# A change to a kernel

A Trainium2 kernel in raw Bass. Each change is traced through the code before it is run; then its result is given, and at the end why.

## The inputs

From the reference program:

~~~python
D_MODEL = 1024
BATCH = 1
SEQ = 256
DEPTH = 2
GRID_W = 64
HEAD_DIM = 128
ATTN_WIDTH = D_MODEL
N_HEADS = ATTN_WIDTH // HEAD_DIM
N_KV_HEADS = 2
GROUP = N_HEADS // N_KV_HEADS
KV_WIDTH = N_KV_HEADS * HEAD_DIM
Q_BLOCK = 128
ROPE_THETA = 10000.0
ROPE_HALF = HEAD_DIM // 2
POOL_WINDOWS = (2, 4, 8, 16)
N_POOL_GROUPS = 4
POOL_WIDTH = D_MODEL // 2
POOL_GROUP_DIM = POOL_WIDTH // N_POOL_GROUPS
IN_COLS = ATTN_WIDTH + 2 * KV_WIDTH + POOL_WIDTH + 2 * D_MODEL
N_PEER_HEADS = 8
PEER_QUERY_DIM = 512
SUBKEY_DIM = PEER_QUERY_DIM // 2
N_KEYS = 128
N_EXPERTS = N_KEYS * N_KEYS
PEER_TOPK = 16
TOKEN_BLOCK = 128
N_ADA = 6
EPS = 1e-6
DEPTH_2 = 4
N_MIXERS = 3
HEAD_DIM_2 = 64
ROT_DIM = HEAD_DIM_2 // 4
ROPE_THETA_2 = 500000.0
NORM_EPS = 1e-6
D_FF = 4 * D_MODEL
DIFF_HEADS = D_MODEL // (2 * HEAD_DIM_2)
DIFF_QK_WIDTH = DIFF_HEADS * 2 * HEAD_DIM_2
DIFF_V_DIM = 2 * HEAD_DIM_2
DIFF_IN = 2 * DIFF_QK_WIDTH + DIFF_HEADS * DIFF_V_DIM
DENSE_Q_BLOCK = 128
MOBA_TOPK = 3
def setup_inputs(seed=0):
    out = dict(first_inputs(seed))
    for name, value in second_inputs(seed + 1).items():
        if name != "x":
            out[name + "_2"] = value
    return out
def setup_inputs(seed=0):
    import zlib
    import numpy as np
    out = dict(_drawn_inputs(seed))
    spreads = {}
    factors = {'q_norm_w': 8.0,
     'k_norm_w': 8.0,
     'pool_scale': 2.972,
     'mlp_norm_g_2': 3.204,
     'diff_lam_q2_2': 4.059,
     'diff_subln_g_2': 3.852,
     'swa_b_in_2': 25.668,
     'swa_sinks_2': 18.377,
     'final_norm_g_2': 7.86}
    for name, (base, spread) in spreads.items():
        noise = np.random.default_rng([zlib.crc32(name.encode()), seed]).standard_normal(out[name].shape)
        drawn = base * np.exp(spread * noise) if base else spread * noise
        out[name] = __import__('jax').numpy.asarray(drawn.astype(out[name].dtype))
    for name, factor in factors.items():
        out[name] = (out[name] * factor).astype(out[name].dtype)
    return out
~~~

## The kernel

This version passes the check below. Parts that the changes do not touch are left out, as marked.

~~~python
from contextlib import ExitStack
import concourse.bass as bass
import numpy as np
from concourse import mybir
F32 = mybir.dt.float32
F32R = mybir.dt.float32r
I32 = mybir.dt.int32
U32 = mybir.dt.uint32
ALU = mybir.AluOpType
ACT = mybir.ActivationFunctionType
AX = mybir.AxisListType.X
P = 128
D = 1024
S = 256
NT = S // P
KC = D // P
UC = 512
RING = 4
RING2 = 2
NPC = 4
DEPTH = 2
EPS = 1e-6
N_ADA = 6
HD1 = 128
NQ1, NKV1 = 8, 2
NPG = 4
PH = 8
NKEY = 128
NEXP = NKEY * NKEY
TOPK = 16
GB = 8
# ... lines 32 to 39 stand in the diff
D_FF = 4096
SWA_IN = 1280
IN_UNITS = [(n * UC, UC) for n in range(6)]
SWA_UNITS = [(D, 256), (0, UC), (UC, 256), (UC + 256, 256)]
POOL_WINDOWS = (2, 4, 8, 16)
CONSTS = [("ident", 128), ("cos", 128), ("sin", 128), ("zero", 512), ("causal", 512),
          ("band", 512), ("pool", 2048), ("inv", 8), ("iota", 16),
          ("m32", 128), ("g16", 16), ("m8", 128)]
COFF = {}
CW = 0
for _n, _w in CONSTS:
    COFF[_n] = (CW, CW + _w)
    CW += _w
CRES = COFF["m8"][0]
def const_table():
    t = np.zeros((P, CW), np.float32)
    def put(name, a):
        lo, hi = COFF[name]
        t[:, lo:hi] = a.reshape(P, hi - lo)
    put("ident", np.eye(P, dtype=np.float32))
    tok = np.arange(S)
    inv1 = (1.0 / (np.float32(10000.0) ** (np.arange(0, 64, 2, dtype=np.float32) / np.float32(64)))).astype(np.float32)
    ang = np.stack([(tok // 64).astype(np.float32)[:, None] * inv1,
                    (tok % 64).astype(np.float32)[:, None] * inv1], 1)
    for name, f in (("cos", np.cos), ("sin", np.sin)):
        a = f(ang.astype(np.float64)).astype(np.float32).reshape(NT, P, 64)
# ... lines 66 to 160 left out
def program(nc, T, out):
    with ExitStack() as ctx:
# ... lines 163 to 183 left out
        vbuf = sb("vbuf", [P, GB, D])
# ... lines 185 to 202 left out
        vals = sb("vals", [P, 2, TOPK])
        idxu = sb("idxu", [P, 2, TOPK], U32)
        idxf = sb("idxf", [P, 2, TOPK])
        posu = sb("posu", [P, 3, TOPK], U32)
        posfl = sb("posfl", [P, 4, TOPK])
        base_f = sb("base_f", [P, 1])
        tops = sb("tops", [P, 4, TOPK])
        nmx = sb("nmx", [P, 4, 1])
        smax = sb("score_max", [P, 2, NT])
        eidx = sb("eidx", [P, 4, TOPK], U32)
        hdot = sb("hdot", [P, 4, TOPK])
        gel = sb("gel", [P, 4, TOPK])
        eg = sb("eg", [P, 4, TOPK])
        ers = sb("ers", [P, 4, 2])
        actw = sb("actw", [P, 4, TOPK])
# ... lines 218 to 232 left out
        wst = rowb[:, 0, :].rearrange("p (b g c) -> p b g c", b=2, g=TOPK)
# ... lines 234 to 238 left out
        eidxT = small[:, 3 * P:3 * P + 4 * TOPK].bitcast(U32).rearrange("p (b n) -> p b n", b=4)
# ... lines 240 to 264 left out
        def idx_at(cb):
            return psS[:, 0, 32 * (cb % 2):32 * (cb % 2) + TOPK]
# ... lines 267 to 305 left out
        s_wide = sem("wide_params_loaded")
# ... lines 307 to 309 left out
        mix_ld = [sem(f"next_mix_slot_loaded{i}") for i in range(2)]
        s_par = sem("params_loaded")
        s_poolw = sem("pool_weights_loaded")
        ld = [sem(f"ring_slot_loaded{i}") for i in range(RING)]
        x_ready = sem("x_ready")
        n_sq = sem("norm_squares")
        n_rec = sem("norm_reciprocal")
        n_rstd = sem("norm_rstd")
# ... lines 318 to 348 left out
        sk_ld = [sem(f"sub_keys_loaded{i}") for i in range(2)]
# ... lines 350 to 356 left out
        u_ld = [sem(f"u_rows_landed{i}") for i in range(GB)]
        v_ld = [sem(f"v_set_landed{i}") for i in range(NSET)]
# ... lines 359 to 373 left out
        xr_ready = sem("token_rows_in_psum")
        h_ready = sem("expert_dots_ready")
        gate_ready = sem("router_exp_ready")
        gelu_ready = sem("gelu_ready")
        rl_done = sem("relu_done")
        a_done = sem("mlp_act_ready")
        hi_ready = sem("piece_high_ready")
        lo_ready = sem("piece_low_ready")
        pc_used = sem("piece_used")
        xh_ready = sem("xT_high_ready")
        xf_ready = sem("first_xT_ready")
        xl_ready = sem("first_xT_low_ready")
        lo3_ready = sem("last_piece_low_ready")
        hd_sq = sem("head_squares_summed")
        gate_read = sem("first_gate_rows_read")
        sq_done = sem("relu_squared")
        ahi_done = sem("act_high_ready")
        lam_e = sem("lambda_exponents")
        lam_x = sem("lambda_exps")
        rope_arg = sem("rope_args_ready")
        rope_cs = sem("rope_tables_ready")
        dchain = sem("dve_step")
        achain = sem("act_step")
        pchain = sem("pool_step")
        s_out = sem("output_stored")
# ... lines 399 to 405 stand in the diff
                   merged_ready, x0_ready, rec0_ready, rstd0_ready, ps0_done, ps0_used, sk_done, sk_used, q_done, q_used, ps_done, ps_used,
                   idx_ready, u_free, v_free, h_ready, xr_ready, gate_ready, gelu_ready,
                   s_m8, ri_ready, it_done, it_used, rw_ready, wt_done, wst_ready,
                   rl_done, a_done, hi_ready, lo_ready, pc_used, xh_ready, xf_ready, xl_ready, lo3_ready, hd_sq, gate_read,
                   achain]]
        def wait_loop(eng, s, value, alone=False):
            eng.wait_ge(s, value)
            if alone and not isinstance(value, int):
                eng.sem_inc(waits_met, 1)
        def layer_end(eng, l):
            eng.sem_inc(arrive, 1)
            wait_loop(eng, go, l + 1)
        block = ctx.enter_context(nc.Block())
        @block.sync
        def _(sp):
            def unit(u, src, *free):
                slot, _ = UNIT_AT[u]
                if free:
                    sp.wait_ge(*free)
                    if free[0] is lo_ready:
                        sp.wait_ge(lo3_ready, free[1] // 3)
                sp.dma_start((raw_unit(slot) if u[0] == "in" or u in FIRST_ADA else ring[:, slot, :, :].rearrange("p k n -> p (k n)"))
                             .rearrange("p (k n) -> p k n", k=KC), src).then_inc(ld[slot], 16)
            def cols_of(w, lo, n):
                return w.rearrange("(k p) n -> p k n", p=P)[:, :, lo:lo + n]
# ... lines 431 to 443 left out
            for l in range(DEPTH):
                sp.dma_start(prow[0:48, :], T["ada_b"][l].rearrange("(r j) -> r j", j=P)).then_inc(s_par, 16)
                sp.dma_start(prow[48:56, :], T["norm_mix_w"][l].rearrange("(r j) -> r j", j=P)).then_inc(s_par, 16)
                sp.dma_start(prow[56:64, :], T["norm_ffn_w"][l].rearrange("(r j) -> r j", j=P)).then_inc(s_par, 16)
                sp.dma_start(prow[64:72, :], T["c"].rearrange("a (r j) -> (a r) j", j=P)).then_inc(s_par, 16)
                sp.dma_start(prow[72:76, :], T["pool_scale"][l].rearrange("(r j) -> r j", j=P)).then_inc(s_par, 16)
# ... lines 450 to 460 left out
                sp.dma_start(wrow[:, 0, :], T["q_norm_w"][l].rearrange("(a d) -> a d", a=1).to_broadcast([P, HD1])).then_inc(s_wide, 16)
                sp.dma_start(wrow[:, 1, :], T["k_norm_w"][l].rearrange("(a d) -> a d", a=1).to_broadcast([P, HD1])).then_inc(s_wide, 16)
                sp.dma_start(mixw[:, :, :], T["pool_mix_w"][l].rearrange("g c d -> c g d")).then_inc(s_wide, 16)
# ... lines 464 to 467 left out
                for g in range(2):
                    lo = (3 * g + 2) * D
                    sp.dma_start(rowb[:, g, :], T["ada_b"][l][lo:lo + D].rearrange("(a d) -> a d", a=1).to_broadcast([P, D])).then_inc(s_wide, 16)
# ... lines 471 to 483 left out
                sp.dma_start(poolw, T["w_pool_o"][l].rearrange("(k p) n -> p k n", p=P)).then_inc(s_poolw, 16)
                unit(("w", 0), cols_of(T["w_out"][l], 0, UC), lin_done, 8)
                unit(("w", 1), cols_of(T["w_out"][l], UC, UC))
                def query_load(h, j, first):
# ... lines 488 to 491 left out
                    sp.dma_start(ring[:, j, :, :], cols_of(T["w_query"][l], h * UC, UC)
                                 if isinstance(h, int) else
                                 T["w_query"][l].rearrange("(k p) (h n) -> h p k n", p=P, n=UC)[h]).then_inc(ld[j], 16)
                def keys_load(h, j, first):
                    if not first:
                        wait_loop(sp, sk_done, h - 1)
                    sp.dma_start((pr if first else skn)[:, j, :, :], T["sub_keys"][l].rearrange("h q n d -> h n q d")[h]).then_inc(sk_ld[j], 16)
                def mix_load(n, *free):
                    sp.wait_ge(*free)
                    for t in range(2):
                        sp.dma_start(mix_at[n % 2][t], cols_of(T["ada_w"][1 - l], n * UC, UC)[:, 4 * t:4 * t + 4, :]).then_inc(mix_ld[n % 2], 16)
# ... lines 503 to 515 left out
                with sp.Fori(1, PH // 2) as hp:
                    for j in range(2):
                        query_load(2 * hp + j, j, False)
                        keys_load(2 * hp + j, j, False)
                sp.wait_ge(v_free, NSET * 2 * PH)
                sp.dma_start(ring[:, 0, :, :], cols_of(T["w_in"][l + 1] if l + 1 < DEPTH else T["diff_w_in_2"][0], 0, UC)).then_inc(in0_ld, 16)
                if l + 1 == DEPTH:
                    sp.wait_ge(xr_ready, 2 * PH)
                    sp.dma_start(expert_gain, T["final_norm_w"].rearrange("(a d) -> a d", a=1).to_broadcast([P, D])).then_inc(s_fin, 16)
                wait_loop(sp, arrive, 4 * l + 4, alone=True)
                for group in cleared:
# ... lines 527 to 531 left out
            for i, m in enumerate(MIXERS2):
# ... lines 533 to 541 left out
                def unit2(src, kc=KC, cols=UC):
# ... lines 543 to 546 left out
                    sp.dma_start(dst.rearrange("p (k n) -> p k n", k=kc), src).then_inc(ld[slot], 16)
# ... lines 548 to 563 left out
                with sp.Fori(0, 3) as r:
                    for k, src in enumerate((down[2 * r], up[2 * r + 2], down[2 * r + 1], up[2 * r + 3])):
# ... lines 566 to 568 left out
                        sp.dma_start(dst.rearrange("p (k n) -> p k n", k=KC if k % 2 else 4), src).then_inc(ld[at], 16)
# ... lines 570 to 577 left out
        def _(pe):
# ... lines 579 to 737 left out
            with pe.Fori(0, DEPTH) as l:
                C = Counts()
                pe.wait_ge(s_par, 80)
# ... lines 741 to 750 left out
                for n in range(8):
# ... lines 752 to 762 left out
                    if n == 5:
                        pe.wait_ge(pl_cp, 1)
                        pe.wait_ge(s_wide, 80)
# ... lines 766 to 796 left out
                for n in range(2):
                    slot, landed = UNIT_AT["o", n]
                    pe.wait_ge(ld[slot], landed)
# ... lines 800 to 825 left out
                def out_columns(u):
                    slot, landed = UNIT_AT["w", u]
                    pe.wait_ge(ld[slot], landed)
# ... lines 829 to 852 left out
                pe.wait_ge(s_poolw, 16)
# ... lines 854 to 866 left out
                def query_keys(h, j):
                    wait_loop(pe, sk_ld[j], 16 if isinstance(h, int) and h < 2 else (h - j) * 8 + 16)
                    if not (isinstance(h, int) and h == 0):
                        wait_loop(pe, ps_used, h)
                        wait_loop(pe, q_used, 2 * h)
                        wait_loop(pe, sk_used, h)
                    for q in range(2):
                        for c in range(2):
                            mm = pe.transpose(psS[:, 1, (2 * q + c) * NKEY:(2 * q + c + 1) * NKEY],
                                              (pr if isinstance(h, int) and h < 2 else skn)[:, j, q, c * P:(c + 1) * P], ident)
                    mm.then_inc(sk_done, 1)
                    wait_loop(pe, ld[j], (h - j) * 8 + 16 * (QBASE[j] + 1))
# ... lines 879 to 890 left out
                    wait_loop(pe, q_used, 2 * h + 2)
                    for t in range(NT):
                        for q in range(2):
                            for c in range(2):
                                mm = pe.matmul(psS[:, 1, (2 * t + q) * NKEY:(2 * t + q + 1) * NKEY],
                                               qTx[:, 2 * q + c, t * P:(t + 1) * P], skT[:, 2 * q + c, :],
                                               start=(c == 0), stop=(c == 1))
                    mm.then_inc(ps_done, 1)
                def indices_by_pair(c, cb):
                    wait_loop(pe, ri_ready, c + 1)
                    if isinstance(c, int) and c == 1:
                        pe.wait_ge(it_used, 1)
                    pe.matmul(idx_at(cb), rep_i[:, cb % 2, :], cst("g16"), start=True, stop=True,
                              skip_group_check=True).then_inc(it_done, 1)
                def weights_by_pair(h, j, t, ahead=True):
                    cb = NT * j + t
                    c = (h - j) * 2 + cb
                    wait_loop(pe, rw_ready, c + 1)
                    if ahead or cb < 3:
                        wait_loop(pe, it_used, c + 2)
                    pe.matmul(w_at(cb), rep_w, cst("g16"), start=True, stop=True, skip_group_check=True).then_inc(wt_done, 1)
                def expert_sum(h, j, t, ahead=True, asked=False, last=False):
                    cb = NT * j + t
                    c = (h - j) * 2 + cb
                    wait_loop(pe, wst_ready, c + 1)
# ... lines 916 to 922 stand in the diff
                                               vrow(SETROWS * s + b)[:, half * 512:(half + 1) * 512], start=False, stop=last and s == NSET - 1,
                                               skip_group_check=True)
                        if not last or t == 0:
                            mm.then_inc(v_free, 1)
                        elif s == NSET - 1:
                            mm.then_inc(last_sum, 1)
                        if asked and s < 2:
                            query_rows(h + 2, j, 2 * s)
                            query_rows(h + 2, j, 2 * s + 1)
                            if s == 1:
                                key_scores(h + 2)
                normed_rows(0, lambda g: psT[:, g, :])
                query_keys(0, 0)
                pe.wait_ge(sk_used, 1)
                pe.wait_ge(tr_used, tr1 + 4)
                first_query(0)
                tr2 = C.tr
                merged_rows(1)
                first_scores(0)
                pe.wait_ge(lin_used, lin0 + 5)
                rows_back(0)
                pe.wait_ge(lin_used, lin0 + 6)
                half_linear(2, 1, xT, KC, out_columns(0), copied_from(tr2))
                half_linear(3, 1, xT, KC, out_columns(1))
                pe.wait_ge(lin_done, lin0 + 8)
                pe.sem_inc(v_free, NSET - 1)
                indices_by_pair(0, 0)
                pe.wait_ge(tr_used, C.tr)
                normed_rows(1, lambda g: lin[:, g, :])
                C.norm += 1
                pe.wait_ge(ps0_used, 1)
                pe.wait_ge(tr_used, C.tr)
                first_query(1)
                rows_back(1)
                first_scores(1)
                query_keys(1, 1)
                pe.wait_ge(sk_done, 2)
                pe.sem_inc(v_free, 1)
                for part in range(4):
                    query_rows(1, 1, part)
                key_scores(1)
                pe.wait_ge(tr_used, C.tr)
                pe.wait_ge(lin_used, C.lin)
# ... lines 966 to 978 stand in the diff
                        expert_sum(PH - 2 + j, j, t, ahead=(j == 0), last=(j == 1))
                layer_end(pe, l)
            C = Counts(RING2)
            C.slot[0] = -1
            pe.wait_ge(s_rows, 96)
            pe.transpose(psT[:, 0, 0:80], rows2[0:80, :], ident[0:80, 0:80]).then_inc(p_tr, 1)
            pe.wait_ge(p_col, 1)
            def row_groups(C, first, used=None):
                if used is None:
                    pe.wait_ge(x_ready, 1)
                else:
                    pe.wait_ge(lin_used, used)
                for k in range(2 * first, 2 * first + 4, 2):
                    tr_group(C, [x[:, t, (k + b) * P:(k + b + 1) * P] for b in range(2) for t in range(NT)])
            def linear2(cols, tr0=None, between=None):
                for p in range(NPC):
                    if tr0 is not None:
                        pe.wait_ge(tr_used, tr0 + p + 1)
                    linear_piece(cols, p)
                    if between is not None:
                        between(p)
            def linear_piece(cols, p):
                pair = 2 * (C.lin % 2)
                if p == 0 and C.lin >= 2:
                    pe.wait_ge(lin_used, C.lin - 1)
# ... lines 1004 to 1015 left out
            for i, m in enumerate(MIXERS2):
# ... lines 1017 to 1136 left out
                with pe.Fori(0, 3) as r:
# ... lines 1138 to 1146 left out
        def _(act):
# ... lines 1148 to 1152 left out
            def norm(C, layer=None):
                if C.x:
                    act.wait_ge(x_ready, C.x)
# ... lines 1156 to 1158 left out
                for t in range(NT):
                    if t:
                        act.wait_ge(n_sq, 2 * n + 1)
                    elif n:
                        act.wait_ge(n_rstd, n)
                    if layer is not None:
                        wait_loop(act, x_done, 2 * layer + (t + 1), alone=True)
                    act.activation(tokb[:, 0, :], x[:, t, :], ACT.Square, accum_out=st[:, t:t + 1]).then_inc(n_sq, 1)
                act.wait_ge(n_rec, n + 1)
                act.activation(st[:, 4:6], st[:, 2:4], ACT.Sqrt).then_inc(n_rstd, 1)
# ... lines 1169 to 1209 left out
            with act.Fori(0, DEPTH) as l:
# ... lines 1211 to 1213 left out
                def first_high(n, p):
# ... lines 1215 to 1217 left out
                    elif p == 0:
                        act.wait_ge(ld[slot], landed)
# ... lines 1220 to 1260 left out
                def norm_row(t, ready, rec, rstd):
                    act.wait_ge(*ready)
                    act.activation(tokb[:, t, :], x[:, t, :], ACT.Square, accum_out=st[:, t:t + 1]).then_inc(n_sq, 1)
# ... lines 1264 to 1270 left out
                def query_copies(h):
                    wait_loop(act, sk_done, h + 1)
                    act.activation(skT.rearrange("p a k -> p (a k)"), psS[:, 1, :], ACT.Copy).then_inc(sk_used, 1)
                    for half in range(2):
                        wait_loop(act, q_done, 2 * h + half + 1)
                        lo = 2 - 2 * half
                        act.activation(qTx[:, lo:lo + 2, :].rearrange("p a s -> p (a s)"), psS[:, 1, :], ACT.Copy).then_inc(q_used, 1)
                def token_rows(t):
                    act.activation(x_row, tokb[:, t, :], ACT.Copy).then_inc(xr_ready, 1)
                def gate_exp(h, j, t):
                    cb = NT * j + t
                    wait_loop(act, idx_ready, (h - j) * 2 + cb + 1)
                    act.activation(eg[:, cb, :], tops[:, cb, :], ACT.Exp, bias=nmx[:, cb, :],
                                   accum_out=ers[:, cb, 0:1]).then_inc(gate_ready, 1)
                def hidden_gelu(h, j, t):
                    cb = NT * j + t
                    wait_loop(act, h_ready, ((h - j) * 2 + cb) * 16 + 16)
                    act.activation(gel[:, cb, :], hdot[:, cb, :], ACT.Gelu).then_inc(gelu_ready, 1)
                act.wait_ge(sk_done, 1)
                act.activation(skT.rearrange("p a k -> p (a k)"), psS[:, 1, :], ACT.Copy).then_inc(sk_used, 1)
                act.wait_ge(merged_ready, 4)
                first_query_copy(0)
                act.wait_ge(tr_used, 4 + 5 + 4 + 8)
                token_rows(0)
                norm_row(1, (x_ready, 1), (n_rec, 2), n_rstd)
                C.norm += 1
                C.xn += 2
                C.x += 1
# ... lines 1299 to 1313 stand in the diff
                    gate_exp(PH - 2 + j, j, 1)
                    hidden_gelu(PH - 2 + j, j, 1)
                    if j == 0:
                        token_rows(0)
                        gate_exp(PH - 1, 1, 0)
                wait_loop(act, rope_arg, l + 1)
                act.activation(cs2[:, :, :, :].rearrange("p a t f -> p (a t f)"), ang[:, 4:6, :, :].rearrange("p a t f -> p (a t f)"), ACT.Sin).then_inc(rope_cs, 1)
                layer_end(act, l)
            C = Counts(RING2)
            C.slot[0] = -1
            norm(C, DEPTH)
            C.x = 1
            def row_squares(C):
                act.wait_ge(x_ready, C.x)
                n = C.norm
                for t in range(NT):
                    if t:
                        act.wait_ge(n_sq, 2 * n + 1)
                    act.activation(tokb[:, 0, :], x[:, t, :], ACT.Square, accum_out=st[:, t:t + 1]).then_inc(n_sq, 1)
                C.norm += 1
            def row_rstd(C, i):
                act.wait_ge(n_rec, C.norm)
                act.activation(st[:, 4:6], st[:, 2:4], ACT.Sqrt).then_inc(n_rstd, 1)
                act.wait_ge(n_rstd, i + 2)
            def high_at(slot, landed, q0, kind, w, first=False, pieces=range(NPC)):
                if pieces[0] == 0:
                    wait_loop(act, *((in0_ld, 16 * DEPTH + 16) if isinstance(landed, int) and landed == 0 else (ld[slot], landed)))
# ... lines 1341 to 1367 left out
            for i, m in enumerate(MIXERS2):
# ... lines 1369 to 1434 left out
                with act.Fori(0, 3) as r:
# ... lines 1436 to 1454 left out
            act.wait_ge(x_ready, C.x)
# ... lines 1456 to 1458 left out
        def _(dve):
# ... lines 1460 to 1467 left out
            def restart_chain():
                dve.sem_clear(dchain)
                chain[0] = 0
            def norm(C, gain_row=None):
                n = C.norm
                dve.wait_ge(n_sq, 2 * n + 2)
                link(dve.tensor_scalar(st[:, 2:4], st[:, 0:2], 1.0 / D, EPS, ALU.mult, ALU.add))
                link(dve.reciprocal(st[:, 2:4], st[:, 2:4]))
                dve.sem_inc(n_rec, 1)
                dve.wait_ge(n_rstd, n + 1)
# ... lines 1478 to 1486 left out
            def row_stats(C):
                dve.wait_ge(n_sq, 2 * C.norm + 2)
                link(dve.tensor_scalar(st[:, 2:4], st[:, 0:2], 1.0 / D, EPS, ALU.mult, ALU.add))
                link(dve.reciprocal(st[:, 2:4], st[:, 2:4]))
                dve.sem_inc(n_rec, 1)
# ... lines 1492 to 1509 left out
            def residual_unit(C, gates, n):
# ... lines 1511 to 1519 left out
                if n == 1:
                    dve.wait_ge(lin_used, C.lin)
                    dve.sem_inc(x_ready, 1)
# ... lines 1523 to 1532 left out
            def residual_half(C, n, ready, row_scale=None):
# ... lines 1534 to 1544 left out
                if n == 1:
                    dve.wait_ge(lin_used, C.lin)
                    dve.sem_inc(x_ready, 1)
# ... lines 1548 to 1673 left out
            def ada_unit(n, half=None):
# ... lines 1675 to 1677 left out
                if half != 1:
                    dve.wait_ge(ld[slot], landed)
# ... lines 1680 to 1682 left out
            def next_mix_unit(n, half=None):
                q = SUM_AT["mix", n]
                if half != 1:
                    dve.wait_ge(mix_ld[n % 2], 32 * (n // 2 + 1))
# ... lines 1687 to 1713 left out
            with dve.Fori(0, DEPTH) as l:
                C = Counts()
                restart_chain()
# ... lines 1717 to 1747 left out
                dve.wait_ge(s_wide, 80)
# ... lines 1749 to 1815 left out
                def residual_row(t, u):
# ... lines 1817 to 1821 left out
                    if u == 1:
                        dve.wait_ge(lin_used, C.lin)
                        dve.sem_inc(x_ready if t else x0_ready, 1)
                def norm_row(t):
                    dve.wait_ge(n_sq, 2 + t + 1)
                    link(dve.tensor_scalar(st[:, 2 + t:3 + t], st[:, t:t + 1], 1.0 / D, EPS, ALU.mult, ALU.add))
                    link(dve.reciprocal(st[:, 2 + t:3 + t], st[:, 2 + t:3 + t]))
                    dve.sem_inc(n_rec if t else rec0_ready, 1)
                    dve.wait_ge(*((n_rstd, 2) if t else (rstd0_ready, 1)))
# ... lines 1831 to 1859 left out
                merge(0, 1)
                gate_row(1, 0, psS[:, 1, :])
                ada_unit(11, 0)
                row_columns(0, psT_bank)
                merge(1, 0)
                ada_unit(11, 1)
                next_mix_unit(3, 0)
                residual_row(0, 0)
                next_mix_unit(3, 1)
                gate_row(1, 1, psS[:, 1, :])
                residual_row(0, 1)
                norm_row(0)
                scaled_columns(0, psT_bank)
                merge(1, 1)
                row_columns(1, psT_bank)
                dve.wait_ge(s_ada, len(SUMS))
                link(dve.tensor_copy(mix_sums[:, :], psS[:, 0, 256:256 + 4 * NMIX]))
                dve.sem_inc(u_free, GB)
                def top16(src, work, n, v, iu):
                    link(dve.max(v[:, 0:8], src))
                    link(dve.max_index(iu[:, 0:8], v[:, 0:8], src))
                    link(dve.match_replace(work, v[:, 0:8], src, -3e38))
                    link(dve.max(v[:, 8:16], work))
                    link(dve.max_index(iu[:, 8:16], v[:, 8:16], work))
                def topk(h, j, t):
                    for part in range(4):
# ... lines 1886 to 1892 stand in the diff
                        dve.sem_inc(ps_used if t else ps0_used, 1)
                    elif t == 0 and part == 0:
                        wait_loop(dve, ps_done, h + 1)
                        link(dve.tensor_copy(topb[:, :, 0, :], psS[:, 1, :].rearrange("p (a n) -> p a n", n=NKEY)))
                        dve.sem_inc(ps_used, 1)
                    if part < 2:
                        q = part
                        top16(topb[:, 2 * t + q, 0, :], topb[:, 2 * t + q, 1, :], NKEY, vals[:, q, :], idxu[:, q, :])
                        return
                    grid = [P, TOPK, TOPK]
                    def down(a):
                        return a.rearrange("p (a b) -> p a b", b=1).to_broadcast(grid)
                    def along(a):
                        return a.rearrange("p (a b) -> p a b", a=1).to_broadcast(grid)
                    def m(q):
                        return sc2[:, q, :].rearrange("p (a b) -> p a b", a=TOPK)
                    if part == 2:
                        link(dve.tensor_copy(idxf[:, :, :], idxu[:, :, :]))
                        link(dve.tensor_tensor(m(0), down(vals[:, 0, :]), along(vals[:, 1, :]), ALU.add))
                        if not (isinstance(h, int) and h < 2):
                            wait_loop(dve, v_free, h * 8 + (4 * t - 8), alone=True)
                        top16(sc2[:, 0, :], sc2[:, 1, :], 256, tops[:, cb, :], posu[:, 0, :])
                        link(dve.tensor_scalar(nmx[:, cb, :], tops[:, cb, 0:1], -1.0, None, ALU.mult))
                        return
                    link(dve.tensor_scalar(posu[:, 1, :], posu[:, 0, :], 4, None, ALU.logical_shift_right))
                    link(dve.tensor_scalar(posu[:, 2, :], posu[:, 0, :], 15, None, ALU.bitwise_and))
                    link(dve.tensor_copy(posfl[:, 0:2, :], posu[:, 1:3, :]))
                    for q in range(2):
                        link(dve.tensor_tensor(m(2 + q), down(posfl[:, q, :]), along(cst("iota")), ALU.is_equal))
                        link(dve.tensor_tensor(m(4 + q), m(2 + q), along(idxf[:, q, :]), ALU.mult))
                        link(dve.tensor_reduce(posfl[:, 2 + q, :], m(4 + q), AX, ALU.add))
                    link(dve.scalar_tensor_tensor(out=posfl[:, 0, :], in0=posfl[:, 2, :], scalar=float(NKEY), in1=posfl[:, 3, :],
                                                  op0=ALU.mult, op1=ALU.add))
                    link(dve.tensor_scalar(posfl[:, 1, :], posfl[:, 0, :], base_f[:, 0:1], None, ALU.add))
                    link(dve.tensor_copy(eidx[:, cb, :], posfl[:, 1, :]))
                    dve.sem_inc(idx_ready, 1)
                    if not (isinstance(h, int) and h == 0):
                        wait_loop(dve, it_done, h * 2 + (t - 1))
                    dve.tensor_tensor(rep_i[:, cb % 2, :].rearrange("p (a k) -> p a k", k=TOPK),
                                      along8(posfl[:, 1, :]), m8[:, :].rearrange("p (a k) -> p a k", k=TOPK),
                                      ALU.mult).then_inc(ri_ready, 1)
                def along8(a):
                    return a.rearrange("p (a k) -> p a k", a=1).to_broadcast([P, 8, TOPK])
                def take_indices(c, cb):
                    wait_loop(dve, it_done, c + 1)
                    dve.tensor_copy(eidxT[:, cb % 4, :], idx_at(cb)).then_inc(it_used, 1)
                def dots(h, j, t, ahead=True, ranked=True, plan=None, rows_after=None):
                    if plan is None:
                        plan = [[(h + 1, 1 - j, t, part)] if ranked else [] for part in range(4)]
                    cb = NT * j + t
                    c = (h - j) * 2 + cb
# ... lines 1944 to 1950 stand in the diff
                            if rows_after == k:
# ... lines 1952 to 1958 stand in the diff
                    link(dve.scalar_tensor_tensor(out=actw[:, cb, :], in0=eg[:, cb, :], scalar=ers[:, cb, 1:2], in1=gel[:, cb, :],
                                                  op0=ALU.mult, op1=ALU.mult))
                    dve.tensor_tensor(rep_w.rearrange("p (a k) -> p a k", k=TOPK), along8(actw[:, cb, :]),
                                      m8[:, :].rearrange("p (a k) -> p a k", k=TOPK), ALU.mult).then_inc(rw_ready, 1)
                    if ahead:
                        take_indices(c + 1, cb + 1)
                    for part in plan[3]:
                        topk_part(*part)
                def stationaries(h, j, t):
                    cb = NT * j + t
                    c = (h - j) * 2 + cb
                    if not (isinstance(h, int) and h == 0):
                        wait_loop(dve, v_free, h * 8 + 4 * t)
                    wait_loop(dve, wt_done, c + 1)
                    grid = [P, 4, 4, 32]
                    dve.tensor_tensor(wst[:, cb % 2, :, :].rearrange("p (b s) n -> p b s n", b=4),
                                      cst("m32").rearrange("p (a s n) -> p a s n", a=1, s=4).to_broadcast(grid),
                                      w_at(cb).rearrange("p (b s n) -> p b s n", b=4, s=4).to_broadcast(grid),
                                      ALU.mult).then_inc(wst_ready, 1)
                dve.wait_ge(s_m8, 16)
                topk(0, 0, 0)
                rows_back(0)
                residual_row(1, 0)
                take_indices(0, 0)
                residual_row(1, 1)
                norm_row(1)
                C.norm += 1
                C.xn += 2
                C.x += 1
                scaled_columns(1, lin_bank)
                dots(0, 0, 0, plan=[[], [(0, 0, 1, step) for step in range(4)], [], []], rows_after=7)
                stationaries(0, 0, 0)
                dots(0, 0, 1, plan=[[(1, 1, 0, 0), (1, 1, 0, 1)], [(1, 1, 0, 2), (1, 1, 0, 3)],
                                    [(1, 1, 1, 0), (1, 1, 1, 1)], [(1, 1, 1, 2), (1, 1, 1, 3)]])
                stationaries(0, 0, 1)
# ... lines 1994 to 2004 stand in the diff
                for t in range(NT):
                    dots(PH - 1, 1, t, ahead=(t == 0), ranked=False)
                    stationaries(PH - 1, 1, t)
                restart_chain()
                link(dve.tensor_scalar(base_f[:, :], base_f[:, :], float(NEXP), None, ALU.add))
                dve.wait_ge(s_rows, 96)
                link(dve.tensor_copy(posf[:, :], posi[:, :]))
                for t in range(NT):
                    ins = dve.tensor_scalar(ang[:, 0, t, :], cst("inv"), posf[:, t:t + 1], None, ALU.mult)
                link(ins)
                TWO_PI = 2.0 * np.pi
                c1 = 6.28125
                c2 = float(np.array(np.array([TWO_PI - c1], np.float32).view(np.uint32) & np.uint32(0xFFFFF000)).view(np.float32)[0])
                c3 = float(np.float32(TWO_PI - c1 - c2))
                ROUND = 12582912.0
                for q, quarter in ((0, 0.25), (1, 0.0)):
                    a, k, r = ang[:, 0, :, :], ang[:, 1, :, :], ang[:, 4 + q, :, :]
                    link(dve.tensor_scalar(k, a, 1.0 / TWO_PI, quarter, ALU.mult, ALU.add))
                    link(dve.tensor_scalar(k, k, ROUND, None, ALU.add))
                    link(dve.tensor_scalar(k, k, -ROUND, None, ALU.add))
                    link(dve.scalar_tensor_tensor(out=r, in0=k, scalar=-c1, in1=a, op0=ALU.mult, op1=ALU.add))
                    link(dve.scalar_tensor_tensor(out=r, in0=k, scalar=-c2, in1=r, op0=ALU.mult, op1=ALU.add))
                    link(dve.scalar_tensor_tensor(out=r, in0=k, scalar=-c3, in1=r, op0=ALU.mult, op1=ALU.add))
                    if quarter:
                        link(dve.tensor_scalar(r, r, float(np.pi / 2), None, ALU.add))
                    link(dve.tensor_scalar(r, r, 3.1415925, -3.1415925, ALU.min, ALU.max))
                dve.sem_inc(rope_arg, 1)
                for t in range(NT):
                    if t == 0:
                        dve.wait_ge(v_free, NSET * 2 * PH)
# ... lines 2035 to 2059 left out
            restart_chain()
# ... lines 2061 to 2064 left out
            dve.sem_inc(x_ready, 1)
# ... lines 2066 to 2069 left out
            for i, m in enumerate(MIXERS2):
# ... lines 2071 to 2088 left out
                if m is SWA:
                    dve.wait_ge(s_late, 32)
                    dve.wait_ge(n_rstd, i + 2)
# ... lines 2092 to 2206 left out
                with dve.Fori(0, 3) as r:
# ... lines 2208 to 2226 left out
            dve.wait_ge(n_rstd, DEPTH2 + 2)
# ... lines 2228 to 2232 left out
        def _(pool):
            table = {"u": T["expert_u"].rearrange("l e d -> (l e) d"), "v": T["expert_v"].rearrange("l e d -> (l e) d")}
            with pool.Fori(0, DEPTH) as l:
# ... lines 2236 to 2240 left out
                def u_rows(c, g):
# ... lines 2242 to 2244 left out
                    if n >= GB:
                        pool.wait_ge(h_ready, n - GB + 4)
                    else:
                        pool.wait_ge(u_free, n + 4)
                    for k in range(4 * g, 4 * g + 4):
                        pool.indirect_dma_start(
                            out=ubuf[:, (16 * c + k) % GB, :], out_offset=None, in_=table["u"],
                            in_offset=bass.IndirectOffsetOnAxis(ap=eidx[:, c % 4, k:k + 1], axis=0),
                        ).then_inc(u_ld[(16 * c + k) % GB], 16)
                def v_rows(q):
# ... lines 2255 to 2258 left out
                    for b in range(SETROWS):
                        g = 4 * b + s
                        pool.indirect_dma_start(
                            out=vrow(SETROWS * s + b), out_offset=None, in_=table["v"],
                            in_offset=bass.IndirectOffsetOnAxis(ap=eidxT[:, c % 4, g:g + 1], axis=0),
                        ).then_inc(v_ld[s], 16)
                for c in range(NT * PH):
# ... lines 2266 to 2269 left out
                for q in range(NSET * NT * PH - VLAG, NSET * NT * PH):
# ... lines 2271 to 2300 left out
~~~

## The check

Each version is built for the chip and then run in the instruction-level simulator with its race detector on. The run must end, and the outputs must be finite and agree with the reference within bounds. A version can fail by a data race, a semaphore race, a deadlock, NaN or inf, wrong values, a read of memory that it has not written, or a refusal by the build. The simulator fills memory that was never written with NaN and refuses most reads of bytes that still belong to an earlier tile.

## Change 1, to the kernel above

~~~diff
--- before.py
+++ after.py
@@ -32,8 +32,6 @@
 NSET = 4
 SETROWS = TOPK // NSET
 VLAG = 2
-LANDED = 16 * PH * NT * TOPK // GB
-VLANDED = 16 * SETROWS * PH * NT
 DEPTH2 = 4
 HD2 = 64
 ROT = 16
@@ -399,7 +397,7 @@
         arrive = sem("layer_arrived")
         go = sem("layer_go")
         waits_met = sem("waits_met")
-        cleared = [ld, sk_ld, mix_ld, [s_par, s_wide, s_poolw, x_ready, n_sq, n_rec, n_rstd,
+        cleared = [ld, sk_ld, mix_ld, u_ld, v_ld, [s_par, s_wide, s_poolw, x_ready, n_sq, n_rec, n_rstd,
                    xn_ready, tr_done, tr_used, lin_done, lin_used, p_tr, p_col, s_ada,
                    acc_ready, qk_ready, hn_sq, hn_rs, sc_done, sc_used, sm_max,
                    ex_done, pn_done, pt_copied, pt_done, pv_done, pv_used, pl_mm, pl_cp, tok_ready,
@@ -916,7 +914,7 @@
                     for s in range(NSET):
                         if s == 2 and ahead:
                             indices_by_pair(c + 2, cb + 2)
-                        wait_loop(pe, v_ld[s], l * VLANDED + (h - j) * 128 + 64 * (cb + 1))
+                        pe.wait_ge(v_ld[s], 64 * (c + 1))
                         for half in range(2):
                             for b in range(4):
                                 mm = pe.matmul(lin[32 * b:32 * b + 32, 2 * half + t, :], wst[:, cb % 2, 4 * b + s, :],
@@ -966,13 +964,12 @@
                 for b in range(4):
                     mm = pe.matmul(lin[:, b, :], ident, cst("zero"), start=True, stop=False, skip_group_check=True)
                 indices_by_pair(1, 1)
-                with pe.Fori(0, PH // 2 - 1) as hp:
-                    for j in range(2):
-                        weights_by_pair(2 * hp + j, j, 0)
-                        query_keys(2 * hp + 2 + j, j)
-                        expert_sum(2 * hp + j, j, 0, asked=True)
-                        weights_by_pair(2 * hp + j, j, 1)
-                        expert_sum(2 * hp + j, j, 1)
+                for h in range(PH - 2):
+                    weights_by_pair(h, h % 2, 0)
+                    query_keys(h + 2, h % 2)
+                    expert_sum(h, h % 2, 0, asked=True)
+                    weights_by_pair(h, h % 2, 1)
+                    expert_sum(h, h % 2, 1)
                 for j in range(2):
                     for t in range(NT):
                         weights_by_pair(PH - 2 + j, j, t, ahead=(j == 0))
@@ -1299,15 +1296,15 @@
                 first_query_copy(1)
                 query_copies(1)
                 gate_exp(0, 0, 0)
-                with act.Fori(0, PH // 2 - 1) as hp:
-                    for j in range(2):
-                        hidden_gelu(2 * hp + j, j, 0)
-                        token_rows(1)
-                        gate_exp(2 * hp + j, j, 1)
-                        query_copies(2 * hp + 2 + j)
-                        hidden_gelu(2 * hp + j, j, 1)
-                        token_rows(0)
-                        gate_exp(2 * hp + j + 1, 1 - j, 0)
+                for h in range(PH - 2):
+                    j = h % 2
+                    hidden_gelu(h, j, 0)
+                    token_rows(1)
+                    gate_exp(h, j, 1)
+                    query_copies(h + 2)
+                    hidden_gelu(h, j, 1)
+                    token_rows(0)
+                    gate_exp(h + 1, 1 - j, 0)
                 for j in range(2):
                     hidden_gelu(PH - 2 + j, j, 0)
                     token_rows(1)
@@ -1886,7 +1883,6 @@
                         topk_part(h, j, t, part)
                 def topk_part(h, j, t, part):
                     cb = NT * j + t
-                    restart_chain()
                     if isinstance(h, int) and h == 0 and part == 0:
                         dve.wait_ge(ps_done if t else ps0_done, 1)
                         link(dve.tensor_copy(topb[:, 2 * t:2 * t + 2, 0, :], psS[:, 1, 2 * t * NKEY:(2 * t + 2) * NKEY].rearrange("p (a n) -> p a n", n=NKEY)))
@@ -1944,7 +1940,7 @@
                     wait_loop(dve, xr_ready, c + 1)
                     for k in range(TOPK):
                         n = 16 * cb + k
-                        wait_loop(dve, u_ld[n % GB], l * LANDED + (h - j) * 64 + 16 * (n // GB + 1))
+                        dve.wait_ge(u_ld[n % GB], 32 * c + 16 * (k // GB + 1))
                         dve.tensor_tensor_reduce(ubuf[:, n % GB, :], ubuf[:, n % GB, :], x_row, 1.0, 0.0,
                                                  ALU.mult, ALU.add, hdot[:, cb, k:k + 1]).then_inc(h_ready, 1)
                         if k in (3, 7, 11):
@@ -1952,7 +1948,7 @@
                                 rows_back(1)
                             for part in plan[k // 4]:
                                 topk_part(*part)
-                    wait_loop(dve, gate_ready, c + 1, alone=True)
+                    dve.wait_ge(gate_ready, c + 1)
                     restart_chain()
                     link(dve.reciprocal(ers[:, cb, 1:2], ers[:, cb, 0:1]))
                     wait_loop(dve, gelu_ready, c + 1)
@@ -1994,11 +1990,10 @@
                 for t in range(NT):
                     dots(1, 1, t)
                     stationaries(1, 1, t)
-                with dve.Fori(1, PH // 2 - 1) as hp:
-                    for j in range(2):
-                        for t in range(NT):
-                            dots(2 * hp + j, j, t)
-                            stationaries(2 * hp + j, j, t)
+                for h in range(2, PH - 2):
+                    for t in range(NT):
+                        dots(h, h % 2, t)
+                        stationaries(h, h % 2, t)
                 for t in range(NT):
                     dots(PH - 2, 0, t)
                     stationaries(PH - 2, 0, t)
~~~

### Trace

1. The hunks, in order.
 - Constants `LANDED` and `VLANDED` are deleted.
 - `cleared` gains `u_ld` (8 semaphores) and `v_ld` (4).
 - `expert_sum` waits `v_ld[s]` for `64 * (c + 1)`, without `l`.
 - The PE head loop becomes Python `range(PH - 2)`.
 - The Activation head loop does likewise.
 - `topk_part` loses `restart_chain()`.
 - `dots` waits `u_ld[n % GB]` for `32 * c + 16 * (k // GB + 1)`.
 - `dots` waits `gate_ready` plainly, not through `wait_loop(..., alone=True)`.
 - The Vector head loop becomes `range(2, PH - 2)`.
 No buffer, bank, shape or operand changes.

2. `u_ld` targets. The old value in a layer is `(h - j) * 64 + 16 * (n // GB + 1)` with n = 16cb + k. Since c = 2(h-j) + cb, 32c = 64(h-j) + 32cb, and 16*(n//8) = 32cb + 16*(k//8).
 - First trip, c=0, k=0: 16 both ways.
 - Middle, h=3, j=1, t=0: cb=2, c=6, k=9. Old: 128 + 16*(41//8+1) = 224. New: 192 + 32 = 224.
 - Last, c=15, k=15: 480 + 32 = 512, which equals the deleted `LANDED` = 16*8*2*16/8 = 512.
 Each c puts two gathers of 16 on each slot, so a layer brings 512. The targets agree if each layer starts from 0.

3. `v_ld` targets. Old: `(h-j)*128 + 64*(cb+1)` = 64*(2(h-j)+cb+1) = 64*(c+1). Each set receives four gathers of 16 per c. At c=0 the target is 64, at c=7 it is 512, and at c=15 it is 1024 = `VLANDED` (16*4*8*2). These also need a zero at the layer start.

4. Is the clear ordered with every increment and wait? The sync queue clears after `wait_loop(sp, arrive, 4 * l + 4, alone=True)`, so four engines have arrived. `layer_end(pe, l)` follows the last `expert_sum`, whose waits cover all four `v_ld[s]` at 1024. The Vector queue reaches 512 on each of the eight `u_ld` at `dots(PH - 1, 1, 1)`: k = 8..15 visits each slot with target 512. The Trainium skill's DMA page says that only the full increment means that the data landed; 512 and 1024 are the sums of all full increments, so no gather is still pending at the clear. The new layer's gathers come from Pool, which must be one of the four that arrive, and `go` follows the clear in `layer_end`. The clear loop's body and Pool's tail are left out. The same mechanism already carries `ld` and `sk_ld`, which DMAs also increment, and `u_ld` and `v_ld` are lists like them. The clear is ordered by `arrive` and `go`.

5. Does another printed place still expect running totals? Apart from their declarations and `cleared`, `u_ld` and `v_ld` appear only in `u_rows` and `v_rows` (increments) and in the two waits altered. `u_rows` gates on `h_ready` and `u_free`, both already cleared per layer. No printed line names `LANDED` or `VLANDED` any more.

6. Loop bounds. `pe.Fori(0, PH // 2 - 1)` gives hp = 0, 1, 2 and h = 0..5; `range(6)` gives the same. That `Fori`'s end is exclusive is confirmed by `sp.Fori(1, PH // 2)` issuing loads for heads 2..7. The Vector loop `Fori(1, 3)` gives h = 2..5, and `range(2, 6)` matches. `h % 2` equals the old j in each. The tail of heads 6 and 7 is untouched, so each head runs once.

7. With h now a plain int, does an `isinstance(h, int)` branch change side?
 - `query_keys` is called with h+2 = 2..7: `h < 2` is false, so it waits `(h-j)*8+16` (h=2: 32; h=7, j=1: 64) and reads `skn`, as before.
 - `indices_by_pair(c + 2, cb + 2)`: c+2 is at least 2, so the `c == 1` wait stays off.
 - `topk_part` from the loop gets h+1 = 3..6: the `h == 0` arm is false, the `t == 0 and part == 0` arm waits `ps_done` for h+1, and `not (h < 2)` keeps the `v_free` wait. At h=3, t=0 that is 24-8 = 16.
 - The `it_done` wait and the one in `stationaries` exclude only h == 0, and heads 2..5 keep them.
 - On PE, h = 0 and 1 were symbolic and are now ints. `weights_by_pair` and the printed part of `expert_sum` do not test h's type, and their callees get h+2.
 `query_rows` has its body left out; the verdict cannot rest on it. Its visible call `query_rows(1, 1, part)` already passes an int.

8. Activation order. For h=5, j=1 the last call is `gate_exp(6, 0, 0)`: cb=0, c=12, target `idx_ready` 13. The old trip hp=2, j=1 called `gate_exp(6, 0, 0)` too. `hidden_gelu(5, 1, 1)` waits `h_ready` for (8+3)*16+16 = 192 = 12*16, the end of c=11. `query_copies(h + 2)` waits `sk_done` h+3, then `q_done` 2h+5 and 2h+6, unchanged.

9. The removed `restart_chain()` in `topk_part`. It cleared `dchain` and set `chain[0]` to 0. Could a link now wait for a wrong count? Under a hardware loop the Python count must repeat per trip, but the inner Vector loop is now unrolled, so `chain[0]` runs on in step with `dchain`. The only printed loop left around these calls is `dve.Fori(0, DEPTH)`, whose body opens with `restart_chain()`, so layer 1 starts at zero. `dots` still restarts once per c. The body of `link` is left out; `dve.sem_inc(idx_ready, 1)` directly after a linked write of `eidx` relies on that write having finished, so `link` waits after its instruction and nothing is outstanding at the remaining clear.

10. What went away with the removed clear: no wait. The counts grow by the few dozen links of the `topk_part` calls between two restarts, well below the 1024 that `v_ld` reaches.

11. The `alone=True` waits. `wait_loop` adds `sem_inc(waits_met, 1)` only for a symbolic value. The `gate_ready` wait is now an int and drops it, as does the `v_free` wait in `topk_part`. Does anything wait on `waits_met`? No printed line does. After `gate_ready` at c+1 the read of `ers` still follows its exp, so that ordering survives.

12. Slot reuse across the layer edge. In layer 1, `dots(0, 0, 0)` at k=0 waits for 16. If the clear failed, a leftover 512 would let it read stale rows; step 4 shows that the clear precedes `go`. The count is honest at the first read.

13. Weighing. The targets equal the old ones less the layer term, the trips match, and the visible type tests keep their sides. The riskiest new access is the first `ubuf` read of layer 1 against a reset `u_ld`; `wait_loop(sp, arrive, 4 * l + 4, alone=True)` with `go` closes it. What remains is the unseen bodies of `query_rows`, `link` and the clear loop. The forecast is a pass.

Verdict before the run: it passes the check (chance of passing: 86 in 100).

### Result

The version deadlocked.

~~~text
DeadlockException: Deadlock detected!
simulate(): machine quiescent with 29 timeline(s) still parked — deadlock:
  core 0 I-11116: parked on SemWait { wait: SyncWait { sync_type: semaphore, id: 162, ant_name: Some("u_rows_landed1"), wait_mode: sem_ge_imm, wait_value: Some(64), wait_reg: None }, receive_overhead_ns: 7 }
  core 0 I-14853: parked on Pool's wait for descriptor-ring space: semaphore 169 is at 64 and must reach 1088, the software DGE's count for a DMA issued earlier. If it was cleared without a dma_reset, or decremented other than by inc_swdge_sem(mode="sub"), Pool hangs here on hardware too.
  core 0 I-16474: parked on SemWait { wait: SyncWait { sync_type: semaphore, id: 156, ant_name: Some("peer_query_done"), wait_mode: sem_ge_reg, wait_value: None, wait_reg: Some("SP_tmp_397") }, receive_overhead_ns: 0 }
[cut]
~~~

## Trying a fix

The message, cut at the end, parks Pool on descriptor-ring space: semaphore 169 is at 64 and must reach 1088. That is 1024 + 64: one layer's four-gather sets on a `v_ld` semaphore (likely `v_ld[0]`) plus layer 1's first set. Adding `u_ld, v_ld` to `cleared` wiped the 1024, but the software DGE's count ran on. Step 4's comparison with `ld` and `sk_ld` fails: the sync queue fills those, while Pool's `indirect_dma_start` fills these. `u_rows_landed1` at 64 is Vector's layer-1 wait at c=1, k=9 (32 + 32), starved by Pool; `peer_query_done` likely follows. Both lists must leave `cleared`, and both waits need `l` times the layer total again. A reset protocol would touch unprinted clearing code, so running totals are the smaller cure.

~~~diff
--- before.py
+++ after.py
@@ -33,4 +33,6 @@
 SETROWS = TOPK // NSET
 VLAG = 2
+LANDED = 16 * PH * NT * TOPK // GB
+VLANDED = 16 * SETROWS * PH * NT
 DEPTH2 = 4
 HD2 = 64
@@ -398,5 +400,5 @@
         go = sem("layer_go")
         waits_met = sem("waits_met")
-        cleared = [ld, sk_ld, mix_ld, u_ld, v_ld, [s_par, s_wide, s_poolw, x_ready, n_sq, n_rec, n_rstd,
+        cleared = [ld, sk_ld, mix_ld, [s_par, s_wide, s_poolw, x_ready, n_sq, n_rec, n_rstd,
                    xn_ready, tr_done, tr_used, lin_done, lin_used, p_tr, p_col, s_ada,
                    acc_ready, qk_ready, hn_sq, hn_rs, sc_done, sc_used, sm_max,
@@ -915,5 +917,5 @@
                         if s == 2 and ahead:
                             indices_by_pair(c + 2, cb + 2)
-                        pe.wait_ge(v_ld[s], 64 * (c + 1))
+                        wait_loop(pe, v_ld[s], l * VLANDED + 64 * (c + 1))
                         for half in range(2):
                             for b in range(4):
@@ -1941,5 +1943,5 @@
                     for k in range(TOPK):
                         n = 16 * cb + k
-                        dve.wait_ge(u_ld[n % GB], 32 * c + 16 * (k // GB + 1))
+                        wait_loop(dve, u_ld[n % GB], l * LANDED + 32 * c + 16 * (k // GB + 1))
                         dve.tensor_tensor_reduce(ubuf[:, n % GB, :], ubuf[:, n % GB, :], x_row, 1.0, 0.0,
                                                  ALU.mult, ALU.add, hdot[:, cb, k:k + 1]).then_inc(h_ready, 1)
~~~

Nothing clears the gather semaphores any more, so Pool's target of 1088 is reached by 1024 + 64. Layer 1 waits for 512 + 16 on a `u_ld` slot and 1024 + 64 on a `v_ld` set, matching the increments; the last targets are 1024 and 2048. The unrolled heads and the removed chain clears stay. The remaining risks are more register-valued waits from `l` in unrolled code, and a fault in layer 1 or later that the deadlock hid. Chance of passing: 88 in 100.

The patched version passed the check.

The run confirms the running totals and, beside them, the unrolled head loops without `restart_chain()` in `topk_part`; the patched version was not run on a chip. The patch cures the fault and gives up the per-layer reset of `u_ld` and `v_ld`. "Both lists must leave `cleared`" is too strong: the message leaves a `dma_reset` open. The `u_ld` half was not run alone, so its need is not proven.

## Why change 1 failed

The deciding rule comes from the message: for ring space, Pool waits until a semaphore reaches "the software DGE's count for a DMA issued earlier", and a clear "without a dma_reset" leaves that count standing. Pool hangs so "on hardware too", it says. The clear loop's body is left out; that it makes no effective `dma_reset` follows from the 64 against 1088, not from a printed line. Before the change Pool's wait could be met because `u_ld` and `v_ld` stood outside `cleared`; their consumers therefore added the layer's total.

The trace in hindsight. Step 4 went wrong. It said "The same mechanism already carries `ld` and `sk_ld`, which DMAs also increment, and `u_ld` and `v_ld` are lists like them." The Trainium skill's DMA page separates hardware descriptors from those that Pool's cores write into SBUF rings. The step checked only that the clear was ordered with increments and waits; the result does not contradict that part.

Step 5 looked for running totals only in the printed lines and missed the descriptor generator's own. Step 12 holds for the first read, since a leftover 512 would have let Vector past its wait for 64 at c = 1, but it too checked only the consumer's wait. Step 13 then named that read as the riskiest access and left Pool's own wait out of what remained. A sign stood in the code: of the printed semaphore lists, only these two were kept out of `cleared`, and their waits carried `l * LANDED` and `l * VLANDED`.

The arithmetic of steps 2 and 3 recounts correctly. The unrolled loops and the removed `restart_chain()` of steps 6 to 11 also stand in the patched version, which passed.

To carry over. When a change clears or decrements a semaphore, check which queue's DMAs increment it: one that Pool's software-generated DMAs increment is also counted for descriptor-ring space, so a clear without a `dma_reset`, or a decrement other than by `inc_swdge_sem(mode="sub")`, can leave Pool waiting for the old total.
